# Two-layer transformer trunk: gated feed-forward, sparse-attention mixers, RMS norms

A Trainium2 kernel in Tile, and a series of changes to it. Each change is traced through the code, then its result is given.

The kernel keeps the activations of 256 tokens in `X` and runs six phases, feed-forward, mixer and feed-forward for each of two layers, followed by a final norm. Weights arrive by DMA through `Stream`, which splits each unit into a high part on ScalarE and a low part on VectorE or GpSimd, and `three` multiplies the parts on TensorE into PSUM banks tagged A to D. Squares of `X` are accumulated in `state["sq"]`, `norm_sum` and `inv_rms` turn them into a reciprocal root by a bit-level seed and two refinement steps, and `norm_bcast` spreads it over the partitions. In the mixer, `c_scores`, `c_normalize` and `c_transpose` form the compressed-block attention, whose weights multiply `VC` beside the other attention branches. Pools with fixed slot counts per tag hold the tiles, and tracked dependencies on each tile order the engines.

## The inputs

The reference program's inputs, by name, type and shape:

~~~text
x: float32 [1, 256, 1024]
norm_ffn1: float32 [2, 1024]
w_ffn1_gate: float32 [2, 1024, 2816]
w_ffn1_up: float32 [2, 1024, 2816]
w_ffn1_down: float32 [2, 2816, 1024]
norm_mix: float32 [2, 1024]
w_in: float32 [2, 1024, 2840]
pos_ck: float32 [2, 32, 64]
w_ck1: float32 [2, 2048, 256]
w_ck2: float32 [2, 256, 64]
pos_cv: float32 [2, 32, 64]
w_cv1: float32 [2, 2048, 256]
w_cv2: float32 [2, 256, 64]
w_out: float32 [2, 1024, 1024]
norm_ffn2: float32 [2, 1024]
w_ffn2_gate: float32 [2, 1024, 2816]
w_ffn2_up: float32 [2, 1024, 2816]
w_ffn2_down: float32 [2, 2816, 1024]
norm_final: float32 [1024]
~~~

## The kernel

This version passes the check below. Parts that the changes do not touch are left out, as marked.

~~~python
from contextlib import ExitStack
import numpy as np
import concourse.bass as bass
from concourse import mybir
from concourse._compat import with_exitstack
F32 = mybir.dt.float32
BF16 = mybir.dt.bfloat16
F32R = mybir.dt.float32r
I32 = mybir.dt.int32
AF = mybir.ActivationFunctionType
OP = mybir.AluOpType
AX = mybir.AxisListType
D, S, L, DH = 1024, 256, 2, 64
FF = 2816
KT = D // 128
NJ = FF // 128
EPS = 1e-6
LAST = (0, 2, 1, 3, 4, 6, 5, 7)
WARM = 24
NEG = -1e30
ROT = 16
THETA = 500000.0
NC_, CS, CL = 15, 16, 32
GCOL = 280
MOBA0 = 512 + 768 + 24
NORMS = [("norm_ffn1", 0), ("norm_mix", 0), ("norm_ffn2", 0),
         ("norm_ffn1", 1), ("norm_mix", 1), ("norm_ffn2", 1), ("norm_final", None)]
PHASES = [("ffn1", 0), ("mix", 0), ("ffn2", 0), ("ffn1", 1), ("mix", 1), ("ffn2", 1)]
def phase_units(ph, l):
    u = []
    if ph != "mix":
        for p in range(NJ // 2):
            for j in (2 * p, 2 * p + 1):
                u += [("gate", ph, l, j), ("up", ph, l, j)]
            if p:
                u += [("down", ph, l, 2 * p - 2), ("down", ph, l, 2 * p - 1)]
# ... lines 37 to 41 left out
    for i in (0, 2):
        u += [feat("mk", i), feat("mk", i + 1), feat("mq", i), feat("mq", i + 1)]
    u += [("mv", 0, l, i) for i in range(4)]
    u += [("out", 0, l, i) for i in range(8)]
    return u
V_SPLIT = [(0, 3), (3, 6), (6, 8)]
def unit_cols(u):
    if u[0] == "v":
        a, b = V_SPLIT[u[3]]
        return (b - a) * GCOL
    return 1024
def all_units(phases):
    return [u for ph, l in phases for u in phase_units(ph, l)]
def pair_cols(base, a, b):
    return [(base + a * DH, base + (a + 1) * DH), (base + b * DH, base + (b + 1) * DH)]
ROWS = [None] * DH
# ... lines 58 to 60 left out
ROWS = [next(_rest) if r is None else r for r in ROWS]
def unit_data(u, w):
    kind, what, l, i = u
    if kind in ("gate", "up"):
        a = w[f"w_{what}_{kind}"][l][:, i * 128:(i + 1) * 128]
        return a.reshape(KT, 128, 128).transpose(1, 0, 2)
    if kind == "down":
        return w[f"w_{what}_down"][l][i * 128:(i + 1) * 128]
    if kind == "in":
        if what == "q":
            cols = pair_cols(0, i, 4 + i)
        elif what == "kv":
            cols = [(512 + i * 128, 512 + (i + 1) * 128)]
        else:
            base = MOBA0 + (512 if what == "mk" else 0)
            cols = [(base + i * 128, base + (i + 1) * 128)]
        a = np.concatenate([w["w_in"][l][:, s:e] for s, e in cols], axis=1)
        if what != "kv" or i in (2, 4):
            a = a.reshape(D, 2, DH)[:, :, ROWS].reshape(D, 128)
        return a.reshape(KT, 128, 128).transpose(1, 0, 2)
    if kind == "v":
        a0, b0 = V_SPLIT[i]
        m = w["w_in"][l]
        a = np.concatenate([m[:, 512 + 384:512 + 512], m[:, 512 + 640:512 + 768], m[:, 1280:1304]], axis=1)
        return a.reshape(KT, 128, GCOL)[a0:b0].transpose(1, 0, 2)
    if kind == "mv":
        a = w["w_in"][l][:, MOBA0 + 1024:MOBA0 + 1536]
        return a.reshape(KT, 128, 512)[2 * i:2 * i + 2].transpose(1, 0, 2)
    if kind == "out":
        m = w["w_out"][l]
        if i < 4:
            return np.concatenate([m[i * DH:(i + 1) * DH], m[(4 + i) * DH:(5 + i) * DH]], axis=0)
        return m[i * 128:(i + 1) * 128]
    raise KeyError(kind)
def constants():
    half = ROT // 2
    inv = np.power(np.float32(THETA), -(np.arange(0, ROT, 2, dtype=np.float32) / np.float32(ROT))).astype(np.float32)
    ang = np.arange(S, dtype=np.float32)[:, None] * inv[None, :]
    cos, sin = np.cos(ang).astype(np.float32), np.sin(ang).astype(np.float32)
    C = np.ones((128, S), np.float32)
    Sg = np.zeros((128, S), np.float32)
    for h in range(2):
        for d in range(half):
            C[h * 64 + 8 * d] = C[h * 64 + 8 * d + 4] = cos[:, d]
            Sg[h * 64 + 8 * d] = -sin[:, d]
            Sg[h * 64 + 8 * d + 4] = sin[:, d]
    tri = np.where(np.arange(128)[None, :] <= np.arange(128)[:, None], 0.0, NEG).astype(np.float32)
    mask = np.concatenate([np.zeros((128, 128), np.float32), tri], axis=1)
    ident = np.eye(128, dtype=np.float32)
    sel = np.zeros((128, 2, 2, 16), np.float32)
    for kv in range(2):
        for half_ in range(2):
            r0 = kv * 64 + half_ * 32
            for g in range(2):
                for n in range(NC_):
                    sel[r0 + g * NC_ + n, kv, g, n] = 1.0
            sel[r0 + 30, kv, :, :NC_] = 1.0
    vm = np.zeros((4, 2, 16, 4, 2), np.float32)
    for r in range(4):
        for g in range(2):
            vm[r, g, :NC_, r, g] = 1.0
    t = np.arange(S)
    ok = (np.arange(16)[None, :] * CS + CL - 1 <= t[:, None]) & (np.arange(16)[None, :] < NC_)
    cv = ok.astype(np.float32).reshape(2, 128, 16).transpose(1, 0, 2)
    cm = np.where(ok, 0.0, NEG).astype(np.float32).reshape(2, 128, 16).transpose(1, 0, 2)
    parts = {"ident": ident, "C": C, "Sg": Sg, "mask": mask, "sel": sel.reshape(128, 64),
             "vm": vm.reshape(128, 8), "cv": cv.reshape(128, 32), "cm": cm.reshape(128, 32)}
    return parts
CONST = constants()
CONST_AT, _o = {}, 0
for _n, _a in CONST.items():
    CONST_AT[_n] = (_o, _a.shape[1])
    _o += _a.shape[1]
CONST_COLS = _o
SMALL_AT, _o = {}, 0
for _n, _c in [(f"{k}{l}", c) for l in range(L) for k, c in (("pos", 32), ("w2k", 256), ("w2v", 128))]:
    SMALL_AT[_n] = (_o, _c)
    _o += _c
SMALL_COLS = _o
def small_data(w):
    parts = []
    for l in range(L):
        pos = np.stack([w[n][l].reshape(16, 128) for n in ("pos_ck", "pos_cv")])
        parts.append(pos.transpose(2, 0, 1).reshape(128, 32))
        k2 = w["w_ck2"][l][:, ROWS].reshape(2, 128, 1, 64)
        parts.append(np.concatenate([k2, k2], axis=2).transpose(1, 0, 2, 3).reshape(128, 256))
        parts.append(w["w_cv2"][l].reshape(2, 128, 64).transpose(1, 0, 2).reshape(128, 128))
    return np.ascontiguousarray(np.concatenate(parts, axis=1))
def gain_data(w):
    g = [w[n] if l is None else w[n][l] for n, l in NORMS]
    return np.ascontiguousarray(np.stack([a.reshape(KT, 128) for a in g]).transpose(2, 0, 1).reshape(128, 56))
def compress_data(w):
    a = np.stack([w["w_ck1"], w["w_cv1"]], axis=1).reshape(L, 2, 4, 4, 128, 256)
    return np.ascontiguousarray(a.transpose(0, 2, 4, 1, 3, 5))
class Stream:
    def __init__(self, nc, dram, units, raw_pool, hl_pool, n_raw, n_hl):
        self.nc, self.dram, self.units = nc, dram, units
        self.raw_pool, self.raw_free = raw_pool, n_raw
        self.hl_pool, self.hl_free = hl_pool, n_hl
        self.off, o = [], 0
        for u in units:
            self.off.append(o)
            o += 128 * unit_cols(u)
        self.raw, self.parts, self.waiting = {}, {}, None
        self.at_dma = self.at_split = self.at_use = 0
    def loads(self, n=99):
        while n and self.raw_free and self.at_dma < len(self.units):
            i = self.at_dma
            c = unit_cols(self.units[i])
            t = self.raw_pool.tile([128, 1024], F32, name="wraw")
# ... lines 171 to 178 left out
    def pieces(self, i):
        c = unit_cols(self.units[i])
        return [(0, c // 2), (c // 2, c)] if i < 2 else [(0, c)]
    def split(self, n=1, reserve=0, pool=False):
        while n and self.at_split < len(self.units) and self.hl_free > reserve:
            i = self.at_split
            self.loads()
            if i not in self.raw:
                self.low()
                self.loads()
            c = unit_cols(self.units[i])
            raw = self.raw.pop(i)
            hi = self.hl_pool.tile([128, 1024], F32R, name="whi")
            lo = self.hl_pool.tile([128, 1024], F32R, name="wlo")
            for a, b in self.pieces(i):
                self.nc.scalar.copy(hi[:, a:b], raw[:, a:b])
            self.low()
            self.waiting = (i, c, raw, hi, lo, self.nc.gpsimd if pool else self.nc.vector)
            self.hl_free -= 1
            self.at_split += 1
            n -= 1
    def low(self):
        if self.waiting:
            i, c, raw, hi, lo, eng = self.waiting
            self.waiting = None
            eng.tensor_sub(lo[:, :c], raw[:, :c], hi[:, :c].bitcast(F32))
            self.parts[i] = (hi, lo)
            self.raw_free += 1
            self.loads()
    def pump(self, n=9, reserve=1, pool=False):
        self.split(n, reserve, pool)
    def use(self, *expect):
# ... lines 211 to 214 left out
        while i not in self.parts:
            if self.waiting and self.waiting[0] == i:
                self.low()
                break
# ... lines 219 to 222 left out
    def done(self, i):
        self.parts.pop(i)
        self.hl_free += 1
@with_exitstack
def trunk(ctx, tc, xin, wst, w1st, gains, glast, cst, small, out, phases=PHASES, n_raw=5, n_hl=7):
    nc = tc.nc
    V, A, G, T = nc.vector, nc.scalar, nc.gpsimd, nc.tensor
    base = ctx.enter_context(tc.tile_pool(name="base", bufs=1))
    rawp = ctx.enter_context(tc.tile_pool(name="raw", bufs=n_raw))
    hlp = ctx.enter_context(tc.tile_pool(name="hl", bufs=n_hl))
    mp = ctx.enter_context(tc.tile_pool(name="mix", bufs=1))
    ps = ctx.enter_context(tc.tile_pool(name="ps", bufs=1, space=bass.MemoryType.PSUM))
    st = Stream(nc, wst, all_units(phases), rawp, hlp, n_raw, n_hl)
    def load_aside(dst, src):
        with tc.issue_after(st.last):
            nc.sync.dma_start(dst, src)
    BUFS = {"A": 4, "B": 2, "C": 1, "D": 1}
    def bank(tag):
        return ps.tile([128, 512], F32, name="ps" + tag, tag="ps" + tag, bufs=BUFS[tag])
    X = base.tile([128, KT, S], F32, name="X")
    g_t = base.tile([128, 56], F32, name="g")
    ones = base.tile([128, 1], F32, name="ones")
    warm = base.tile([128, 1], F32, name="warm")
    sm_t = base.tile([128, SMALL_COLS], F32, name="small")
    cs_t = base.tile([128, CONST_COLS], F32, name="const")
    V.memset(ones, 1.0)
    zero = base.tile([128, 256], BF16, name="zero")
    V.memset(zero, 0.0)
    idle = bank("A")
    for _ in range(WARM):
        T.matmul(idle[:, :256], zero[:, :128], zero, start=True, stop=True)
    nc.scalar.dma_start(X[:, :2], xin[:, :2])
    nc.scalar.dma_start(g_t, gains)
    A.activation(warm, ones, AF.Square)
    st.loads(1)
    for k in range(2, KT, 2):
        nc.sync.dma_start(X[:, k:k + 2], xin[:, k:k + 2])
    st.loads()
    nc.scalar.dma_start(cs_t[:, :128], cst[:, :128])
    def con(n):
        a, c = CONST_AT[n]
        return cs_t[:, a:a + c]
    def sml(n):
        a, c = SMALL_AT[n]
        return sm_t[:, a:a + c]
    ident = con("ident")
    gcol = g_t.rearrange("p (n k) -> p n k", n=7)
    SW = base.tile([128, 4, S], F32, name="SW")
    KC = base.tile([128, 32], F32, name="KC")
    G.memset(SW, 0.0)
    G.memset(KC, 0.0)
    state = {}
    def x_split(d, ni, eng):
        xh, g = state["xh"][:, d], gcol[:, ni, d:d + 1]
        if eng is A:
            A.activation(xh, X[:, d], AF.Copy, scale=g)
        else:
            V.tensor_scalar(xh, X[:, d], g, None, op0=OP.mult)
        V.scalar_tensor_tensor(state["xl"][:, d], X[:, d], g, xh.bitcast(F32), op0=OP.mult, op1=OP.subtract)
    def x_new():
        state["xh"] = base.tile([128, KT, S], F32R, name="xh")
        state["xl"] = base.tile([128, KT, S], F32R, name="xl")
    def x_block(i, pair):
        if pair == 0:
            x_new()
            state["sq"] = mp.tile([128, 2, S], F32, name="sqacc", tag="P", bufs=3)
        d0 = 2 * pair
        for d in (d0, d0 + 1):
            x_split(d, i, A)
        if pair == 0:
            A.activation(state["sq"], X[:, d0:d0 + 2], AF.Square)
        else:
            q = mp.tile([128, 2, S], F32, name="sqt", tag="P", bufs=3)
            A.activation(q, X[:, d0:d0 + 2], AF.Square)
            G.tensor_add(state["sq"], state["sq"], q)
    def x_start():
        x_new()
        sq = state["sq"] = mp.tile([128, 2, S], F32, name="sqacc", tag="P", bufs=3)
        for d in range(KT):
            x_split(d, 0, V if d in (1, 3, 7) else A)
        G.tensor_mul(sq, X[:, :2], X[:, :2])
        for d in range(2, KT, 2):
            q = mp.tile([128, 2, S], F32, name="sqt", tag="P", bufs=3)
            if d == 2:
                G.tensor_mul(q, X[:, d:d + 2], X[:, d:d + 2])
            else:
                A.activation(q, X[:, d:d + 2], AF.Square)
            G.tensor_add(sq, sq, q)
    def last_block(d):
        n = LAST.index(d)
        if n == 0:
            state["yg"] = mp.tile([128, 2, D], F32, name="yg", tag="mixn", bufs=1)
            state["y"] = [bank(t) for t in "BBC"]
            state["ss"] = bank("D")
        ss, yg, gain = state["ss"], state["yg"], state["gain"]
        if n == 3:
            state["y"].append(bank("A"))
        y = state["y"][n % 4].rearrange("p (n b c) -> p n b c", n=2, b=2)[:, n // 4]
        q = mp.tile([128, S], F32, name="sqd", tag="qs", bufs=6)
        A.activation(q, X[:, d], AF.Square)
        if 0 < n < KT - 3:
            G.tensor_add(q, q, state["sq"])
        state["sq"] = q
        if n >= KT - 4:
            for blk in range(2):
                T.matmul(ss[:, blk:blk + 1], q[:, blk * 128:(blk + 1) * 128], ones, start=n == KT - 4 and blk == 0,
                         stop=n == KT - 1, skip_group_check=True)
        for blk in range(2):
            T.transpose(y[:, blk], X[:, d, blk * 128:(blk + 1) * 128], ident)
        c = slice(d * 128, (d + 1) * 128)
        if n < KT - 1:
            V.tensor_mul(yg[:, :, c], y, gain[:, None, c].to_broadcast([128, 2, 128]))
        else:
            state["y"] = y
    def last_norm():
        rs, yg = inv_rms(state["ss"], V), state["yg"]
        c = LAST[-1] * 128
        for blk, a, b in ((1, 0, 256), (0, 0, 512), (1, 256, c), (0, 512, c), (1, c, D), (0, c, D)):
            y, r = yg[:, blk, a:b], rs[:, blk:blk + 1]
            if a == c:
                V.scalar_tensor_tensor(y, state["y"][:, blk], r, state["gain"][:, a:b], op0=OP.mult, op1=OP.mult)
            elif blk:
                V.tensor_scalar(y, y, r, None, op0=OP.mult)
            else:
                A.activation(y, y, AF.Copy, scale=r)
        for q, blk, a, b in ((nc.sync, 1, 0, 256), (nc.scalar, 0, 0, 512), (nc.sync, 1, 256, c), (nc.sync, 1, c, D),
                             (nc.sync, 0, 512, D)):
            q.dma_start(out[blk * 128:(blk + 1) * 128, a:b], yg[:, blk, a:b])
    INV = -3.0 / 16
    def inv_rms(ss, eng):
        v = base.tile([128, 2, 2], F32, name="nv", bufs=2)
        y = base.tile([128, 2], F32, name="ny", bufs=2)
        t = base.tile([128, 2], F32, name="nt", bufs=2)
        u = base.tile([128, 2], F32, name="nu", bufs=2)
        def plus_times(o, a, c, b, scale):
            if eng is V:
                V.scalar_tensor_tensor(o, a, c, b, op0=OP.add, op1=OP.mult)
            else:
                G.tensor_scalar(u, a, c, scale, op0=OP.add, op1=OP.mult)
                G.tensor_mul(o, u, b)
        V.tensor_scalar(v[:, 0], ss[:, :2], 1.0 / D, EPS, op0=OP.mult, op1=OP.add)
        V.tensor_scalar(y.bitcast(I32), v[:, 0].bitcast(I32), 1, None, op0=OP.logical_shift_right)
        eng.tensor_scalar(v[:, 1], v[:, 0], 9.0 / 64, None, op0=OP.mult)
        V.tensor_scalar(y.bitcast(I32), y.bitcast(I32), -1, 0x5F3759DF, op0=OP.mult, op1=OP.add)
        eng.tensor_mul(t, y, y)
        eng.tensor_mul(t, t, v[:, 0])
        plus_times(t, t, -10.0 / 3, t, 1.0)
        plus_times(y, t, 5.0, y, 1.0)
        eng.tensor_mul(t, y, y)
        eng.tensor_mul(t, t, v[:, 1])
        plus_times(y, t, -3.0, y, INV)
        return y
    def norm_sum():
        b = bank("D")
        sq = state["sq"]
        G.tensor_add(sq[:, 0], sq[:, 0], sq[:, 1])
        for blk in range(2):
            T.matmul(b[:, blk:blk + 1], sq[:, 0, blk * 128:(blk + 1) * 128], ones, start=True, stop=True)
        state["rs"] = inv_rms(b, G)
    def norm_bcast(half):
        b = bank("D")
        for blk in range(2):
            T.matmul(b[:, blk * 128:(blk + 1) * 128],
                     state["rs"][:, blk:blk + 1].to_broadcast([128, 128]), ident, start=True, stop=True)
        r = base.tile([128, S], F32, name="rbc")
        A.copy(r, b[:, :S])
        state["rbc"] = r
        if half:
            r5 = base.tile([128, S], F32, name="rbc5")
            A.activation(r5, b[:, :S], AF.Copy, scale=0.5)
            state["rbc5"] = r5
    def load_gain():
        state["gain"] = mp.tile([128, D], F32, name="gain", tag="KM", bufs=1)
        load_aside(state["gain"], bass.AP(tensor=glast.tensor, offset=glast.offset, ap=[[0, 128], [1, D]]))
        V.tensor_scalar(state["gain"], state["gain"], INV, None, op0=OP.mult)
    def three(o, hi, lo, xh, xl, first, last):
        T.matmul(o, hi, xh, start=first, stop=False, skip_group_check=True)
        T.matmul(o, hi, xl, start=False, stop=False, skip_group_check=True)
        T.matmul(o, lo, xh, start=False, stop=last, skip_group_check=True)
    def residual(d, o):
        V.tensor_add(X[:, d], X[:, d], o[:, d % 2 * S:(d % 2 + 1) * S])
    def residual_pair(p, o):
        V.tensor_add(X[:, 2 * p:2 * p + 2], X[:, 2 * p:2 * p + 2], o.rearrange("p (a t) -> p a t", a=2))
    def blk128(t, k):
        return t[:, k * 128:(k + 1) * 128]
    def feature_pair(o, us, interleave=False, by_part=False):
        xh, xl = state["xh"], state["xl"]
        if by_part:
            for i, u in enumerate(us):
                hi, lo = u[1]
                for p, (w, x) in enumerate(((hi, xh), (hi, xl), (lo, xh))):
                    for k in range(KT):
                        T.matmul(o[:, i * S:(i + 1) * S], blk128(w, k), x[:, k], start=i == p == k == 0,
                                 stop=p == 2 and k == KT - 1, skip_group_check=True)
                st.done(u[0])
            return
        order = [(k, i) for k in range(KT) for i in range(len(us))] if interleave else \
                [(k, i) for i in range(len(us)) for k in range(KT)]
        for n, (k, i) in enumerate(order):
            hi, lo = us[i][1]
            three(o[:, i * S:(i + 1) * S], blk128(hi, k), blk128(lo, k), xh[:, k], xl[:, k], n == 0, k == KT - 1)
        for u in us:
            st.done(u[0])
    def ffn(pi, name, l):
        nxt = pi + 1
        gu_tags = ["B", "B", "C", "D"]
        pend = {}
        H = {}
        def gu(j):
            b = bank(gu_tags[j % 4])
            u0 = st.use("gate", name, l, j)
            u1 = st.use("up", name, l, j)
            feature_pair(b, [u0, u1], interleave=j == 0 and pi > 0, by_part=j == 0 and pi == 0)
            pend[j] = b
        def evac(j):
            b = pend.pop(j)
            n = 0 if j == NJ - 1 else 1
            s = mp.tile([128, S], F32, name="hs", tag="PT", bufs=5)
            hp = mp.tile([128, 2, S], F32R, name="hp", tag="qs", bufs=6)
# ... lines 442 to 453 left out
        def down(js, d_outer=False):
            us = {j: st.use("down", name, l, j) for j in js}
            end = d_outer and nxt == len(phases)
            order = [(j, d) for d in (LAST if end else range(KT)) for j in js] if d_outer else \
                    [(j, d) for j in js for d in range(KT)]
            for j, d in order:
                if j == 0 and d % 2 == 0:
                    acc.append(bank("A"))
                hi, lo = us[j][1]
                hh, hl = H[j]
                three(acc[d // 2][:, (d % 2) * S:(d % 2 + 1) * S], blk128(hi, d), blk128(lo, d), hh, hl,
                      j == 0 and d % 2 == 0, j == NJ - 1)
                if end and j == js[-1]:
                    residual(d, acc[d // 2])
                    last_block(d)
                elif d_outer and j == js[-1] and d % 2 == 1:
                    p = d // 2
                    residual_pair(p, acc[p])
                    x_block(nxt, p)
            for j in js:
                st.done(us[j][0])
                del H[j]
        for p in range(NJ // 2):
            gu(2 * p)
            if p == 0:
                norm_sum()
                st.split(1)
                gu(1)
                norm_bcast(True)
                evac(0)
                evac(1)
                continue
            evac(2 * p)
            gu(2 * p + 1)
            evac(2 * p + 1)
            for j in (2 * p - 2, 2 * p - 1):
                down([j])
            if pi == 0 and p == 2:
                load_aside(cs_t[:, 128:], cst[:, 128:])
                load_aside(sm_t, small)
            if nxt == len(phases):
                if p == 4:
                    load_gain()
            elif phases[nxt][0] == "mix" and p >= 5 and p < 9:
                load_w1(l, p - 5)
            st.split(1)
        down([NJ - 2, NJ - 1], d_outer=True)
    def load_w1(l, p):
        if p == 0:
            a = mp.tile([128, 2, 2, 1024], F32, name="W1a", tag="KM", bufs=1)
            state["w1"] = [a[:, 0], a[:, 1]]
        else:
            tag = "mixn" if p == 2 else "late"
            if p >= 2:
                state["w1"].append(mp.tile([128, 2, 1024], F32, name="W1" + tag, tag=tag, bufs=1))
        load_aside(state["w1"][p], w1st[l, p].rearrange("p v i f -> p v (i f)"))
    def mixer(pi, l):
        nxt = pi + 1
        RW = lambda n: mp.tile([128, 4, S], F32, name=n, tag="rw", bufs=3)
        xh, xl = state["xh"], state["xl"]
        def feature_one(o, u, first):
            hi, lo = u[1]
            for k in range(KT):
                three(o, blk128(hi, k), blk128(lo, k), xh[:, k], xl[:, k], first and k == 0, k == KT - 1)
            st.done(u[0])
        def rope_begin(b, raw, sw, ro, ctab):
            src = b.rearrange("p (a t) -> p a t", a=2)
            A.copy(raw, src)
            A.dma_start(sw[0:128:8], raw[4:128:8])
            A.dma_start(sw[4:128:8], raw[0:128:8])
            V.tensor_mul(ro, src, ctab[:, None, :].to_broadcast([128, 2, S]))
        def rope_end(sw, ro, stab):
            G.tensor_mul(sw, sw, stab[:, None, :].to_broadcast([128, 2, S]))
            G.tensor_add(ro, ro, sw)
        QS = {}
        def stack_q(src, key):
            t = mp.tile([128, 2, S], F32R, name="qs", tag="qs", bufs=6)
            A.copy(t[0:64, 0], src[0:64])
            A.copy(t[64:128, 1], src[64:128])
            V.tensor_sub(t[64:128, 0], src[0:64], t[0:64, 0].bitcast(F32))
            V.tensor_sub(t[0:64, 1], src[64:128], t[64:128, 1].bitcast(F32))
            QS[key] = t
        W1 = state.pop("w1")
        HID = bank("C")
        def compress(p):
            w = W1[p].rearrange("p v (i f) -> p v i f", i=4)
            for i2 in range(0, 4, 2):
                for par in range(2):
                    for kv in range(2):
                        i = 4 * p + i2 + par
                        r0 = kv * 64 + par * 32
                        T.matmul(HID[r0:r0 + 32, :S], Fk[kv][:, i, :], w[:, kv, i2 + par, :],
                                 start=i < 2, stop=i >= 14)
        KK = [mp.tile([128, 2, 2, 2, 128], F32R, name=f"KK{g}", bufs=1) for g in range(2)]
        half = (slice(0, 64), slice(64, 128))
        def stack_k():
            for g in range(2):
                src = rotk[half[g]].rearrange("p a (b t) -> p b a t", b=2)
                A.copy(KK[g][half[g], 0], src)
                V.tensor_sub(KK[g][half[g], 1], src, KK[g][half[g], 0].bitcast(F32))
        def repeat_k():
            for g in range(2):
                A.dma_start(KK[g][half[1 - g]].bitcast(F32), KK[g][half[g]].bitcast(F32))
# ... lines 557 to 576 left out
        Fk = [mp.tile([128, 16, 32], F32, name=f"F{kv}", tag="F", bufs=2) for kv in range(2)]
# ... lines 578 to 589 left out
        rs8 = mp.tile([128, 2], F32, name="rs8", bufs=2)
        nrs = mp.tile([128, 2], F32, name="nrs", bufs=2)
# ... lines 592 to 600 left out
        CK = mp.tile([128, S], F32, name="CK", bufs=1)
        SK = mp.tile([128, S], F32, name="SK", bufs=1)
# ... lines 603 to 611 left out
                    def blocks(a):
                        return bass.AP(tensor=a.tensor, offset=a.offset + par, ap=[list(a.ap[0]), [2, 16], [16, NC_]])
# ... lines 614 to 624 left out
        compress(1)
        rope_begin(b3, rawq[:, 2:4], SW[:, 0:2], rotq[:, 2:4], con("C"))
        rope_end(SW[:, 2:4], rotk, SK)
        stack_k()
        st.pump()
        nsa_v(0)
        compress(2)
        rope_end(SW[:, 0:2], rotq[:, 2:4], con("Sg"))
        repeat_k()
        nsa_v(1)
        compress(3)
        hid = mp.tile([128, S], F32, name="hid", tag="PT", bufs=5)
# ... lines 637 to 639 left out
        def c_hidden():
            b = bank("A")
            for ft in range(2):
                T.matmul(b[:, ft * 64:(ft + 1) * 64], hid[:, ft * 128:(ft + 1) * 128], con("sel"), start=True, stop=True)
            hxt = mp.tile([128, 2, 128], F32, name="hxt", tag="PT", bufs=5)
            hx, ht = hxt[:, 0], hxt[:, 1]
            A.copy(hx, b[:, :128])
            G.tensor_mul(ht, hx, hx)
            G.tensor_scalar(ht, ht, 0.044715, 1.0, op0=OP.mult, op1=OP.add)
            G.tensor_mul(ht, ht, hx)
            A.activation(ht, ht, AF.Tanh, scale=float(np.sqrt(2 / np.pi)))
            G.tensor_scalar(ht, ht, 0.5, 0.5, op0=OP.mult, op1=OP.add)
            gh = mp.tile([128, 2, 5, 32], F32, name="gh", tag="PT", bufs=5)
            h3, x3 = (t.rearrange("p (f c) -> p f c", f=2) for t in (ht, hx))
            G.tensor_mul(gh[:, :, 0], h3[:, :, :32], x3[:, :, :32])
            for ft in range(2):
                G.tensor_mul(gh[:, ft, 1:], h3[:, ft, None, 32:].to_broadcast([128, 4, 32]),
                             x3[:, ft, None, 32:].to_broadcast([128, 4, 32]))
            cmp_["gh"] = gh.rearrange("p f a c -> p f (a c)")
        def c_kv():
# ... lines 660 to 670 left out
            VC = late[:, 1536:].rearrange("p (a d) -> p a d", a=8)
            V.tensor_mul(VC, b[:, None, 64:128].to_broadcast([128, 8, 64]),
                         con("vm")[:, :, None].to_broadcast([128, 8, 64]))
            cmp_["vc"] = VC.rearrange("p (r g) d -> p r (g d)", r=4)
        def c_scores():
            b = bank("A")
            for blk in range(2):
                for r in range(4):
                    c = (blk * 4 + r) * 32
                    T.matmul(b[:, c:c + 32], rawq[:, r, blk * 128:(blk + 1) * 128], KC, start=True, stop=True)
            P = mp.tile([128, 2, 8, 16], F32, name="Pc", bufs=1)
            m = mp.tile([128, 2, 8], F32, name="mc", bufs=1)
            for blk in range(2):
                V.scalar_tensor_tensor(P[:, blk], b[:, blk * 128:(blk + 1) * 128].rearrange("p (h n) -> p h n", h=8),
                                       rs8[:, blk:blk + 1],
                                       con("cm")[:, None, blk * 16:(blk + 1) * 16].to_broadcast([128, 8, 16]),
                                       op0=OP.mult, op1=OP.add)
            V.tensor_reduce(m, P, axis=AX.X, op=OP.max)
            flat = P.rearrange("p b h n -> p (b h) n")
            mb = m.rearrange("p b h -> p (b h)")[:, :, None].to_broadcast([128, 16, 16])
            G.tensor_sub(flat, flat, mb)
            A.activation(P, P, AF.Exp)
            for blk in range(2):
                G.tensor_mul(P[:, blk], P[:, blk],
                             con("cv")[:, None, blk * 16:(blk + 1) * 16].to_broadcast([128, 8, 16]))
            cmp_["p"], cmp_["m"] = P, m
        def c_normalize():
            P, m = cmp_["p"], cmp_["m"]
            V.tensor_reduce(m, P, axis=AX.X, op=OP.add)
            V.tensor_scalar(m, m, 1.0, None, op0=OP.max)
            V.reciprocal(m, m)
            for blk in range(2):
                g = GT[:, 1 - blk].rearrange("p (g r t) -> p r g t", g=2, r=4)[:, :, :, 0]
                mv = m[:, blk].rearrange("p (r g) -> p r g", r=4)
                V.tensor_mul(mv, mv, g)
            flat = P.rearrange("p b h n -> p (b h) n")
            mb = m.rearrange("p b h -> p (b h)")[:, :, None].to_broadcast([128, 16, 16])
            G.tensor_mul(flat, flat, mb)
        def c_transpose():
            b = bank("A")
            P = cmp_["p"]
            for blk in range(2):
                T.transpose(b[:, blk * 128:(blk + 1) * 128], P[:, blk].rearrange("p h n -> p (h n)"), ident)
            t = mp.tile([128, S], F32, name="PcT", bufs=1)
            A.copy(t, b[:, :S])
            cmp_["pT"] = t
        PR, PT = {}, {}
        m0, m1 = con("mask")[:, 128:], con("mask")
        def softmax(key, s1, s0, nb, gates):
            P = mp.tile([128, 3, 2, 128], F32, name="P", tag="P", bufs=3)[:, :, :nb]
            m = mp.tile([128, 2, nb], F32, name=f"mx{nb}", bufs=3)
            nm = mp.tile([128, 2, nb], F32, name=f"nm{nb}", bufs=3)
            sm = mp.tile([128, 2, nb], F32, name=f"sm{nb}", bufs=3)
            mk = m1.rearrange("p (k t) -> p k t", k=2)
            for r in range(nb):
                V.tensor_tensor_reduce(P[:, 0:2, r], s1[:, :, r], mk, rs8[:, 1:2], -3e38, OP.add, OP.max, m[:, 0, r:r + 1])
                V.tensor_tensor_reduce(P[:, 2, r], s0[:, r], m0, rs8[:, 0:1], -3e38, OP.add, OP.max, m[:, 1, r:r + 1])
            V.tensor_scalar(nm, m, -1.0, None, op0=OP.mult)
            for r in range(nb):
                A.activation(P[:, 0:2, r], P[:, 0:2, r], AF.Exp, bias=nm[:, 0, r:r + 1], accum_out=sm[:, 0, r:r + 1])
                A.activation(P[:, 2, r], P[:, 2, r], AF.Exp, bias=nm[:, 1, r:r + 1], accum_out=sm[:, 1, r:r + 1])
            PR[key] = (P, sm, nb, gates)
        def normalize(key):
            P, sm, nb, gates = PR[key]
            V.reciprocal(sm, sm)
            if gates is None:
                V.tensor_scalar(sm, sm, 1.0, None, op0=OP.min)
            else:
                V.scalar_tensor_tensor(sm, sm, 1.0, gates, op0=OP.min, op1=OP.mult)
            for r in range(nb):
                G.tensor_mul(P[:, 0:2, r], P[:, 0:2, r], sm[:, 0, r:r + 1, None].to_broadcast([128, 2, 128]))
                G.tensor_mul(P[:, 2, r], P[:, 2, r], sm[:, 1, r:r + 1].to_broadcast([128, 128]))
        def transpose_p(key, tag):
            P, _, nb, _ = PR.pop(key)
            for r in range(nb):
                b = bank(tag)
                for o, s in ((0, 2), (1, 0), (2, 1)):
                    T.transpose(b[:, o * 128:(o + 1) * 128], P[:, s, r], ident)
                t = mp.tile([128, 384], F32, name="PT", tag="PT", bufs=5)
                A.copy(t, b[:, :384])
                PT[key, r] = t
        def pv(o, va, vb_, ta, tb, start):
            for i, (v, t) in enumerate(((va, ta), (vb_, tb))):
                T.matmul(o[i * 64:(i + 1) * 64, :S], v(0), t[:, :S], start=start, stop=False, skip_group_check=True)
            for i, (v, t) in enumerate(((va, ta), (vb_, tb))):
                T.matmul(o[i * 64:(i + 1) * 64, 128:S], v(1), t[:, S:], start=False, stop=True, skip_group_check=True)
        def mix_out(o, hi, lo):
            A.copy(hi, o[:, :S])
            V.tensor_sub(lo, o[:, :S], hi.bitcast(F32))
        def nsa_s(h):
            r, g = divmod(h, 2)
            q = QS[r]
            s1, s0 = bank("B"), bank("C")
            for p in range(2):
                T.matmul(s1, q[:, g, 128:], KK[g][:, p].rearrange("p b r t -> p (b r t)"), start=p == 0, stop=p == 1)
            for p in range(2):
                T.matmul(s0[:, :S], q[:, g, :128], KK[g][:, p, 0].rearrange("p r t -> p (r t)"),
                         start=p == 0, stop=p == 1)
            c = g * 12 + r * 3 + 1
            softmax(h, s1.rearrange("p (b r t) -> p b r t", b=2, r=2), s0[:, :S].rearrange("p (r t) -> p r t", r=2),
                    2, GT[:, :, c:c + 2])
        def nsa_t(h):
            transpose_p(h, "A")
        def nsa_pv(r):
            o = bank("D")
            for br in range(2):
                def v(g):
                    return lambda k: VN[:, k, br * 128 + g * 64:br * 128 + g * 64 + 64]
                pv(o, v(0), v(1), PT.pop((2 * r, br)), PT.pop((2 * r + 1, br)), br == 0)
            T.matmul(o[:, :S], cmp_["vc"][:, r], cmp_["pT"], start=False, stop=True, skip_group_check=True)
            mix_out(o, mxn[:, r, 0], mxn[:, r, 1])
        KM = mp.tile([128, 4, 2, 2, S], F32R, name="KM", tag="KM", bufs=1)
        late = mp.tile([128, 2048], F32, name="late", tag="late", bufs=1)
        VN = late[:, :512].rearrange("p (b c) -> p b c", b=2)
        MV = late[:, 512:1536].rearrange("p (b c) -> p b c", b=2)
        cur, ends, stacks, reps = {}, [], [], []
        def m_feat(which, i):
# ... lines 788 to 792 left out
            if i % 2 == 1:
                h = i // 2
                raw = mp.tile([128, 2, S], F32, name="mraw", tag="F", bufs=2)
# ... lines 796 to 800 left out
        def m_end():
            e = ends.pop(0)
            rope_end(*e[2:])
            stacks.append(e[:2] + e[3:4])
        def m_stack():
            which, h, ro = stacks.pop(0)
            if which == "mq":
                for a in range(2):
                    stack_q(ro[:, a], ("m", 2 * h + a))
                return
            K = KM[:, 2 * h:2 * h + 2]
            for a in range(2):
                A.copy(K[half[a], :, a, 0], ro[half[a]])
                V.tensor_sub(K[half[a], :, a, 1], ro[half[a]], K[half[a], :, a, 0].bitcast(F32))
            reps.append(K)
        def m_repeat():
            K = reps.pop(0)
            for a in range(2):
                A.dma_start(K[half[1 - a], :, a].bitcast(F32), K[half[a], :, a].bitcast(F32))
# ... lines 820 to 837 left out
        GT = mp.tile([128, 2, 24], F32, name="GT", bufs=1)
# ... lines 839 to 844 left out
        mxn = mp.tile([128, 4, 2, S], F32R, name="mixn", tag="mixn", bufs=1)
# ... lines 846 to 893 left out
        def mix_part(k):
            return (mxn[:, k, 0], mxn[:, k, 1]) if k < 4 else (mxm[(k - 4) // 2][:, k % 2, 0], mxm[(k - 4) // 2][:, k % 2, 1])
        wo = {}
        def out_block(k, d):
            if d == 0 and k not in wo:
                wo[k] = st.use("out", l, k)
            if k == 0 and d % 2 == 0:
                acc[d // 2] = bank("A")
            hi, lo = wo[k][1]
            mh, ml = mix_part(k)
            three(acc[d // 2][:, (d % 2) * S:(d % 2 + 1) * S], blk128(hi, d), blk128(lo, d), mh, ml,
                  k == 0 and d % 2 == 0, k == 7)
            if d == KT - 1:
                st.done(wo[k][0])
        def moba_s(h):
            i, a = divmod(h, 2)
            q = QS["m", i]
            s = bank("B")
            for o, t in ((0, 1), (256, 0)):
                for p in range(2):
                    T.matmul(s[:, o:o + S], q[:, a, t * 128:(t + 1) * 128], KM[:, i, a, p], start=p == 0, stop=p == 1)
            softmax(("m", h), s[:, :S].rearrange("p (b r t) -> p b r t", b=2, r=1),
                    s[:, S:S + 128].rearrange("p (r t) -> p r t", r=1), 1, None)
        def moba_t(h):
            transpose_p(("m", h), "C")
        def moba_pv(i):
            o = bank("D")
            def v(a):
                return lambda k: MV[:, k, (2 * i + a) * 64:(2 * i + a + 1) * 64]
            pv(o, v(0), v(1), PT.pop((("m", 2 * i), 0)), PT.pop((("m", 2 * i + 1), 0)), True)
            mix_out(o, *mix_part(4 + i))
        def part(k, e):
            for d in range(4 * e, 4 * e + 4):
                out_block(k, d)
            st.pump()
# ... lines 929 to 1016 left out
def kernel(**inputs):
# ... lines 1018 to 1022 left out
    args = [nc.dram_tensor(n, a.shape, mybir.dt.from_np(a.dtype), kind="ExternalInput").ap()
            for n, a in arrays.items()]
    args.append(nc.dram_tensor("out_x", (S, D), F32, kind="ExternalOutput").ap())
# ... lines 1026 to 1030 left out
~~~

## The check

Each version is built for the chip and then run in the instruction-level simulator with its race detector on. The run must end, and the outputs must be finite and agree with the reference within bounds. A version can fail by a data race (a PSUM bank conflict among them), a semaphore race, a deadlock, NaN or inf, wrong values, a read of memory that it has not written, or a refusal by the build. The simulator fills memory that was never written with NaN and refuses most reads of bytes that still belong to an earlier tile. Tile gives a tile its slot at its first write; tiles of one tag take their slots in the order in which the code first writes them, while other ready work may be reordered; a deadlock over slots is found when the kernel is built.

## Change 1, to the kernel above

~~~diff
--- before.py
+++ after.py
@@ -377,7 +377,7 @@
         sq = state["sq"]
         G.tensor_add(sq[:, 0], sq[:, 0], sq[:, 1])
         for blk in range(2):
-            T.matmul(b[:, blk:blk + 1], sq[:, 0, blk * 128:(blk + 1) * 128], ones, start=True, stop=True)
+            state["at"] = T.matmul(b[:, blk:blk + 1], sq[:, 0, blk * 128:(blk + 1) * 128], ones, start=True, stop=True).ins
         state["rs"] = inv_rms(b, G)
     def norm_bcast(half):
         b = bank("D")
@@ -420,7 +420,12 @@
                 [(k, i) for i in range(len(us)) for k in range(KT)]
         for n, (k, i) in enumerate(order):
             hi, lo = us[i][1]
-            three(o[:, i * S:(i + 1) * S], blk128(hi, k), blk128(lo, k), xh[:, k], xl[:, k], n == 0, k == KT - 1)
+            if n == 10 and interleave:
+                norm_sum()
+            with ExitStack() as e:
+                if n >= 14 and interleave:
+                    e.enter_context(tc.issue_after(state["at"]))
+                three(o[:, i * S:(i + 1) * S], blk128(hi, k), blk128(lo, k), xh[:, k], xl[:, k], n == 0, k == KT - 1)
         for u in us:
             st.done(u[0])
     def ffn(pi, name, l):
@@ -690,9 +695,6 @@
             mb = m.rearrange("p b h -> p (b h)")[:, :, None].to_broadcast([128, 16, 16])
             G.tensor_sub(flat, flat, mb)
             A.activation(P, P, AF.Exp)
-            for blk in range(2):
-                G.tensor_mul(P[:, blk], P[:, blk],
-                             con("cv")[:, None, blk * 16:(blk + 1) * 16].to_broadcast([128, 8, 16]))
             cmp_["p"], cmp_["m"] = P, m
         def c_normalize():
             P, m = cmp_["p"], cmp_["m"]
~~~

The change calls `norm_sum()` inside `feature_pair` at `n == 10` when `interleave` is set, queues later matmuls behind its last matmul through `state["at"]`, and removes the `cv` multiply after the `Exp`. Two things are to be checked: whether `sq[:, 1]` is folded into `sq[:, 0]` exactly once per norm, and whether query rows with no permitted block still contribute zero through `P`.

`gu(j)` passes `interleave=j == 0 and pi > 0`; `order` then has 8 × 2 = 16 entries, so `n == 10` occurs once and `norm_sum()` runs there. `ffn` still calls `norm_sum()` at `p == 0`, directly after `gu(2 * p)`. Both calls add into the same `state["sq"]`. With E and O the even and odd sums that `x_block` left in `sq[:, 0]` and `sq[:, 1]`, the first call leaves E + O in `sq[:, 0]` and the second leaves E + 2O. The second call replaces `state["rs"]`, and `norm_bcast(True)` reads that. For E = O the mean square is 1.5 times too large and the factor is 0.816 of its value, in all 256 rows, at `pi` 1 to 5, since `mixer` also calls `feature_pair` with `interleave=True` ahead of its own `norm_sum()`.

Rows 0 to 30 have `NEG` in all 16 columns of `cm`. Each score is absorbed into -1e30, `Exp` gives sixteen ones, and the weights become gate/16, of which `VC` keeps 15. This second fault enters directly only those 31 rows. Outputs are compared at the end, after the wrong factor has scaled every row.

Verdict: it gives wrong values.

Result: the version gave wrong values.

~~~text
output 0 (1, 256, 1024): relative error 4.399e-01 (under 2e-2 is asked for); farthest at (0, 246, 290): 1.0769399404525757 for -16.574634552001953
~~~

## Change 2, to the kernel above

~~~diff
--- before.py
+++ after.py
@@ -378,7 +378,9 @@
         G.tensor_add(sq[:, 0], sq[:, 0], sq[:, 1])
         for blk in range(2):
             T.matmul(b[:, blk:blk + 1], sq[:, 0, blk * 128:(blk + 1) * 128], ones, start=True, stop=True)
-        state["rs"] = inv_rms(b, G)
+        y = inv_rms(b, G)
+        G.tensor_scalar(y, y, INV, None, op0=OP.mult)
+        state["rs"] = y
     def norm_bcast(half):
         b = bank("D")
         for blk in range(2):
~~~

The change multiplies the result of `inv_rms(b, G)` by `INV` in place on GpSimd before storing it in `state["rs"]`. Two things are to be checked: whether `state["rs"]` carries the factor `INV` exactly once when `norm_bcast` reads it, given the scales passed to `plus_times`, and whether the in-place write of `y` is ordered before the matmuls of `norm_bcast` read it.

`norm_sum` calls `inv_rms(b, G)`, so `plus_times` takes its `else` branch: `G.tensor_scalar(u, a, c, scale, op0=OP.add, op1=OP.mult)` and then `G.tensor_mul(o, u, b)`. The last call is `plus_times(y, t, -3.0, y, INV)`. At that point `y` is 8/3 of the refined root and `t` has converged to 1, so the result is (1 - 3) × (-3/16) × 8/3 = 1 times the root. The factor is therefore already inside `y` when `inv_rms` returns. Only the VectorE branch ignores `scale`, and `load_gain` applies `INV` for that path.

The added `G.tensor_scalar` writes `y` in place, and the matmuls of `norm_bcast` read the same tile through `state["rs"]`, so the tracked dependency orders them. What they read is settled: -3/16 of the root, with the sign reversed and the size 0.1875. `A.copy(r, b[:, :S])` puts this in `rbc`, and `rbc5` holds half of it. Each feed-forward phase then works from a normalisation factor that is negative and too small, and the outputs are wrong.

Verdict: it gives wrong values.

Result: the version gave wrong values.

~~~text
output 0 (1, 256, 1024): relative error 1.364e+00 (under 2e-2 is asked for); farthest at (0, 2, 643): -27.162168502807617 for 25.581315994262695
~~~

## Change 3, to the kernel above

~~~diff
--- before.py
+++ after.py
@@ -18,6 +18,7 @@
 LAST = (0, 2, 1, 3, 4, 6, 5, 7)
 WARM = 24
 NEG = -1e30
+FLOOR = -9e29
 ROT = 16
 THETA = 500000.0
 NC_, CS, CL = 15, 16, 32
@@ -697,7 +698,6 @@
         def c_normalize():
             P, m = cmp_["p"], cmp_["m"]
             V.tensor_reduce(m, P, axis=AX.X, op=OP.add)
-            V.tensor_scalar(m, m, 1.0, None, op0=OP.max)
             V.reciprocal(m, m)
             for blk in range(2):
                 g = GT[:, 1 - blk].rearrange("p (g r t) -> p r g t", g=2, r=4)[:, :, :, 0]
~~~

The change adds a constant `FLOOR` and removes the step in `c_normalize` that raises the row sums `m` to at least 1.0 before the reciprocal. Two things are to be checked: whether rows with a permitted block have a sum in `m` that the removed maximum would leave unchanged, and whether every sum reaching `V.reciprocal` is nonzero, including rows that `cv` masks entirely.

`c_scores` subtracts each row's maximum before `A.activation(P, P, AF.Exp)`. In `ok`, block n is permitted from t = 16n + 31, so rows from 31 on have a permitted block. The largest permitted score there becomes exp(0) = 1 and `cv` keeps it. The sum is then 1 or more, and the removed maximum had nothing to raise beyond table rounding.

Rows 0 to 30 have no permitted block. Their 16 columns of `cm` are all `NEG`, so each score becomes -1e30, each difference 0 and each exponential 1. The `G.tensor_mul` by `con("cv")` then sets all 16 to zero, and `V.tensor_reduce(m, P, axis=AX.X, op=OP.add)` writes 0 in all 8 columns of `m[:, 0]` for those 31 partitions. The removed line had turned these zeros into 1.0. Now `V.reciprocal(m, m)` makes them infinite, and the first reader, `V.tensor_mul(mv, mv, g)` at `blk` 0, takes 31 × 8 infinite elements from the tile `mc`. The later product with `P` would be zero times infinity. `FLOOR` is read nowhere in the diff.

Verdict: it produces NaN or inf.

Result: the version produced NaN or inf.

~~~text
NonfiniteError: mc_3114 has 248 nonfinite elements, 24.21875%
~~~

## Change 4, to the kernel above

~~~diff
--- before.py
+++ after.py
@@ -18,6 +18,7 @@
 LAST = (0, 2, 1, 3, 4, 6, 5, 7)
 WARM = 24
 NEG = -1e30
+FLOOR = -9e29
 ROT = 16
 THETA = 500000.0
 NC_, CS, CL = 15, 16, 32
@@ -121,10 +122,11 @@
             vm[r, g, :NC_, r, g] = 1.0
     t = np.arange(S)
     ok = (np.arange(16)[None, :] * CS + CL - 1 <= t[:, None]) & (np.arange(16)[None, :] < NC_)
-    cv = ok.astype(np.float32).reshape(2, 128, 16).transpose(1, 0, 2)
-    cm = np.where(ok, 0.0, NEG).astype(np.float32).reshape(2, 128, 16).transpose(1, 0, 2)
+    cm = np.where(ok, 0.0, NEG).astype(np.float32)
+    cm[:, NC_] = FLOOR
+    cm = cm.reshape(2, 128, 16).transpose(1, 0, 2)
     parts = {"ident": ident, "C": C, "Sg": Sg, "mask": mask, "sel": sel.reshape(128, 64),
-             "vm": vm.reshape(128, 8), "cv": cv.reshape(128, 32), "cm": cm.reshape(128, 32)}
+             "vm": vm.reshape(128, 8), "cm": cm.reshape(128, 32)}
     return parts
 CONST = constants()
 CONST_AT, _o = {}, 0
@@ -361,9 +363,8 @@
                 G.tensor_scalar(u, a, c, scale, op0=OP.add, op1=OP.mult)
                 G.tensor_mul(o, u, b)
         V.tensor_scalar(v[:, 0], ss[:, :2], 1.0 / D, EPS, op0=OP.mult, op1=OP.add)
-        V.tensor_scalar(y.bitcast(I32), v[:, 0].bitcast(I32), 1, None, op0=OP.logical_shift_right)
+        eng.tensor_scalar(y.bitcast(I32), v[:, 0].bitcast(I32), -0.5, float(0x5F3759DF), op0=OP.mult, op1=OP.add)
         eng.tensor_scalar(v[:, 1], v[:, 0], 9.0 / 64, None, op0=OP.mult)
-        V.tensor_scalar(y.bitcast(I32), y.bitcast(I32), -1, 0x5F3759DF, op0=OP.mult, op1=OP.add)
         eng.tensor_mul(t, y, y)
         eng.tensor_mul(t, t, v[:, 0])
         plus_times(t, t, -10.0 / 3, t, 1.0)
@@ -690,22 +691,18 @@
             mb = m.rearrange("p b h -> p (b h)")[:, :, None].to_broadcast([128, 16, 16])
             G.tensor_sub(flat, flat, mb)
             A.activation(P, P, AF.Exp)
-            for blk in range(2):
-                G.tensor_mul(P[:, blk], P[:, blk],
-                             con("cv")[:, None, blk * 16:(blk + 1) * 16].to_broadcast([128, 8, 16]))
             cmp_["p"], cmp_["m"] = P, m
         def c_normalize():
             P, m = cmp_["p"], cmp_["m"]
             V.tensor_reduce(m, P, axis=AX.X, op=OP.add)
-            V.tensor_scalar(m, m, 1.0, None, op0=OP.max)
             V.reciprocal(m, m)
             for blk in range(2):
                 g = GT[:, 1 - blk].rearrange("p (g r t) -> p r g t", g=2, r=4)[:, :, :, 0]
                 mv = m[:, blk].rearrange("p (r g) -> p r g", r=4)
-                V.tensor_mul(mv, mv, g)
+                V.scalar_tensor_tensor(mv, mv, 1.0, g, op0=OP.min, op1=OP.mult)
             flat = P.rearrange("p b h n -> p (b h) n")
             mb = m.rearrange("p b h -> p (b h)")[:, :, None].to_broadcast([128, 16, 16])
-            G.tensor_mul(flat, flat, mb)
+            V.tensor_mul(flat, flat, mb)
         def c_transpose():
             b = bank("A")
             P = cmp_["p"]
~~~

The change replaces the `cv` mask with a `FLOOR` entry in column `NC_` of `cm`, reworks the clamp in `c_normalize`, moves its last multiply to VectorE, and forms the `inv_rms` seed in one instruction. Two things are to be checked: whether fully masked rows put all weight in a column that `VC` zeroes, and whether the one-step seed is accurate enough for the iterations that follow.

Rows 0 to 30 hold -1e30 in columns 0 to 14 of `cm` and now -9e29 in column 15. Near 9e29 one fp32 step is about 7.6e22, so the scores vanish in the sum. The maximum is -9e29; columns 0 to 14 become exp(-1e29) = 0 and column 15 becomes 1. The sum is 1, its reciprocal 1, and column 15 carries the gate. `vm` sets ones only for `:NC_`, so the row of `VC` for n = 15 is zero and the contribution is zero. Rows from 31 on have a real maximum, masked columns give 0, and the sum is at least 1 up to table rounding, which `OP.min` with 1.0 caps. The VectorE product reads and writes tracked tiles.

The seed is `0x5F3759DF` minus half the bits, computed in fp32. Steps of 128 there shift the seed by about 1e-5 relative, while the formula itself is off by up to 3.4e-2. The first refinement leaves 2.5e³, about 1e-4, and the second 1.5e², about 2e-8. Both places hold.

Verdict: it passes the check.

Result: the version passed the check.

## Change 5, to the kernel above

~~~diff
--- before.py
+++ after.py
@@ -303,10 +303,7 @@
         G.tensor_mul(sq, X[:, :2], X[:, :2])
         for d in range(2, KT, 2):
             q = mp.tile([128, 2, S], F32, name="sqt", tag="P", bufs=3)
-            if d == 2:
-                G.tensor_mul(q, X[:, d:d + 2], X[:, d:d + 2])
-            else:
-                A.activation(q, X[:, d:d + 2], AF.Square)
+            G.tensor_mul(q, X[:, d:d + 2], X[:, d:d + 2])
             G.tensor_add(sq, sq, q)
     def last_block(d):
         n = LAST.index(d)
~~~

The change computes all the squares of `x_start` on GpSimd, where those for `d` of 4 and 6 were previously computed by a ScalarE activation. Two things are to be checked: whether each `sqt` tile gets one of the three slots of tag `P` without waiting on a tile that cannot be released, and whether each `G.tensor_add` into `sq` reads a completely written `q`.

`mp` gives tag `P` three slots. `sqacc` is written first and keeps one slot. The `sqt` tiles for d = 2 and d = 4 take the other two. The tile for d = 6 needs the slot of d = 2, whose only reader is `G.tensor_add(sq, sq, q)` of that trip. That add depends on `sq`, its own `q` and nothing from a later trip, and it stands before the d = 6 multiply in the code. The slot comes free and no circle of waits can form.

`G.tensor_mul(q, X[:, d:d + 2], X[:, d:d + 2])` covers the whole [128, 2, 256] tile, and the add reads that same shape. Both now run on GpSimd, where the skill page on that engine warns that consecutive instructions are no barrier between cores. Core k serves partitions 16k to 16k + 15 of each, so every core reads from `q` only what it wrote itself, and the tracked dependency on `q` orders the pair as well. The multiply waits for the DMA into its slice of `X`, and a product of equal operands is the square that `AF.Square` gave.

Verdict: it passes the check.

Result: the version passed the check.

## Change 6, to the kernel above

~~~diff
--- before.py
+++ after.py
@@ -361,9 +361,8 @@
                 G.tensor_scalar(u, a, c, scale, op0=OP.add, op1=OP.mult)
                 G.tensor_mul(o, u, b)
         V.tensor_scalar(v[:, 0], ss[:, :2], 1.0 / D, EPS, op0=OP.mult, op1=OP.add)
-        V.tensor_scalar(y.bitcast(I32), v[:, 0].bitcast(I32), 1, None, op0=OP.logical_shift_right)
+        eng.tensor_scalar(y.bitcast(I32), v[:, 0].bitcast(I32), -0.5, float(0x5F3759DF), op0=OP.mult, op1=OP.add)
         eng.tensor_scalar(v[:, 1], v[:, 0], 9.0 / 64, None, op0=OP.mult)
-        V.tensor_scalar(y.bitcast(I32), y.bitcast(I32), -1, 0x5F3759DF, op0=OP.mult, op1=OP.add)
         eng.tensor_mul(t, y, y)
         eng.tensor_mul(t, t, v[:, 0])
         plus_times(t, t, -10.0 / 3, t, 1.0)
@@ -377,7 +376,7 @@
         sq = state["sq"]
         G.tensor_add(sq[:, 0], sq[:, 0], sq[:, 1])
         for blk in range(2):
-            T.matmul(b[:, blk:blk + 1], sq[:, 0, blk * 128:(blk + 1) * 128], ones, start=True, stop=True)
+            state["at"] = T.matmul(b[:, blk:blk + 1], sq[:, 0, blk * 128:(blk + 1) * 128], ones, start=True, stop=True).ins
         state["rs"] = inv_rms(b, G)
     def norm_bcast(half):
         b = bank("D")
@@ -690,9 +689,6 @@
             mb = m.rearrange("p b h -> p (b h)")[:, :, None].to_broadcast([128, 16, 16])
             G.tensor_sub(flat, flat, mb)
             A.activation(P, P, AF.Exp)
-            for blk in range(2):
-                G.tensor_mul(P[:, blk], P[:, blk],
-                             con("cv")[:, None, blk * 16:(blk + 1) * 16].to_broadcast([128, 8, 16]))
             cmp_["p"], cmp_["m"] = P, m
         def c_normalize():
             P, m = cmp_["p"], cmp_["m"]
~~~

The change forms the `inv_rms` seed with one `eng.tensor_scalar`, stores the last matmul of `norm_sum` in `state["at"]`, and removes the `cv` multiply after the `Exp` in `c_scores`. Two things are to be checked: whether the one-step seed is accurate enough on either engine, and whether rows whose blocks `cm` masks entirely still add nothing to the output through `P` and `VC`.

The seed instruction computes `0x5F3759DF` minus half of the bits of `v[:, 0]` in fp32, on GpSimd for `norm_sum` and on VectorE for `last_norm`. Fp32 steps near 1.6e9 are 128, about 1.5e-5 relative in the seed, against 3.4e-2 for the formula itself. The two refinements reduce this to about 1e-4 and then 2e-8, so the seed is good on either engine.

For t below 31 no block satisfies `ok`, so rows 0 to 30 of `cm` are `NEG` in all 16 columns. Adding -1e30 absorbs each score, the maximum is the same -1e30, the differences are 0 and `Exp` writes sixteen ones. The product with `cv` that set them to zero is gone. `c_normalize` sums 16, the maximum with 1.0 changes nothing, and each column of `P` becomes gate/16. Of the 16 rows of a head, `VC` zeroes only n = 15, so `T.matmul(o[:, :S], cmp_["vc"][:, r], cmp_["pT"]` adds 15/16 of a gated mean of all compressed values, future blocks included. Rows 0 to 30 should receive zero there, and their outputs are wrong.

Verdict: it gives wrong values.

Result: the version gave wrong values.

~~~text
output 0 (1, 256, 1024): relative error 1.560e-01 (under 2e-2 is asked for); farthest at (0, 13, 476): 8.681106567382812 for 21.089815139770508
~~~

## Change 7, on top of change 4

~~~diff
--- before.py
+++ after.py
@@ -363,8 +363,9 @@
                 G.tensor_scalar(u, a, c, scale, op0=OP.add, op1=OP.mult)
                 G.tensor_mul(o, u, b)
         V.tensor_scalar(v[:, 0], ss[:, :2], 1.0 / D, EPS, op0=OP.mult, op1=OP.add)
-        eng.tensor_scalar(y.bitcast(I32), v[:, 0].bitcast(I32), -0.5, float(0x5F3759DF), op0=OP.mult, op1=OP.add)
+        V.tensor_scalar(y.bitcast(I32), v[:, 0].bitcast(I32), 1, None, op0=OP.logical_shift_right)
         eng.tensor_scalar(v[:, 1], v[:, 0], 9.0 / 64, None, op0=OP.mult)
+        V.tensor_scalar(y.bitcast(I32), y.bitcast(I32), -1, 0x5F3759DF, op0=OP.mult, op1=OP.add)
         eng.tensor_mul(t, y, y)
         eng.tensor_mul(t, t, v[:, 0])
         plus_times(t, t, -10.0 / 3, t, 1.0)
~~~

The change replaces the one-instruction seed in `inv_rms` with a VectorE logical shift right followed by a VectorE multiply by -1 and add of `0x5F3759DF`. Two things are to be checked: whether the two `V.tensor_scalar` instructions leave in `y` a seed accurate enough for the iterations, and whether the first `eng.tensor_mul` on `y` is ordered after the second of them when `eng` is GpSimd.

The first instruction is a logical shift, which the skill's page on VectorE scalar operands and raw bits describes as exact on the 32-bit lane, so `y` holds the bits of `v[:, 0]` halved. The second computes `0x5F3759DF` minus that in fp32. The constant rounds to a multiple of 128, and near 1e9 the result has steps of 64, so the seed moves by about 1e-5 relative while the formula is off by up to 3.4e-2. The cubic step leaves 2.5e³, about 1e-4, and the last step 1.5e², about 2e-8.

Both shifts of view, `y.bitcast(I32)` and `y`, name one tile, so its first three accesses are tracked together: the shift writes it, the second `V.tensor_scalar` reads and rewrites it at equal addresses, and `eng.tensor_mul(t, y, y)` reads it. Each read after a write is kept in order, between the two VectorE instructions and from VectorE to GpSimd alike. `eng.tensor_scalar(v[:, 1], v[:, 0], ...)` in between touches only `v`. GpSimd therefore squares the finished seed.

Verdict: it passes the check.

Result: the version passed the check.
